# A change to a kernel

A Trainium2 kernel in raw Bass. Each change is traced through the code before it is run; then its result is given, and at the end why.

## The inputs

From the reference program:

~~~python
D_MODEL = 1024
BATCH = 1
SEQ = 512
DEPTH = 1
GMLP_WIDTH = 512
GMLP_GROUPS = 4
GMLP_GROUP_DIM = GMLP_WIDTH // GMLP_GROUPS
CHUNK = 128
ATTN_PATTERNS = ((128, 1), (512, 4), (2048, 16))
N_ATTN_GROUPS = len(ATTN_PATTERNS)
HEADS_PER_GROUP = 4
HEAD_DIM = 128
ATTN_GROUP_WIDTH = HEADS_PER_GROUP * HEAD_DIM
ATTN_WIDTH = N_ATTN_GROUPS * ATTN_GROUP_WIDTH
ROPE_DIM = HEAD_DIM // 4
ROPE_THETA = 500000.0
N_BRANCHES = 2
D_FF = 4 * D_MODEL
D_IN = 2 * GMLP_WIDTH + 3 * ATTN_WIDTH + N_BRANCHES * D_MODEL
NORM_EPS = 1e-6
MASK_VALUE = -1e30
DEPTH_2 = 2
CHUNK_2 = 64
N_MIXERS = 4
N_A = len(range(0, DEPTH_2, N_MIXERS))
N_B = len(range(1, DEPTH_2, N_MIXERS))
N_C = len(range(2, DEPTH_2, N_MIXERS))
N_D = len(range(3, DEPTH_2, N_MIXERS))
EPS = 1e-6
Q_BLOCK = 128
MLA_HEADS = 16
MLA_NOPE = 64
MLA_ROPE = 32
MLA_QK = MLA_NOPE + MLA_ROPE
MLA_V = 64
MLA_Q_RANK = 384
MLA_KV_RANK = 256
ROPE_BASE = 10000.0
ML_HEADS = 4
ML_QK = D_MODEL // 8
ML_V = D_MODEL // 4
def setup_inputs(seed=0):
    out = dict(first_inputs(seed))
    for name, value in second_inputs(seed + 1).items():
        if name != "x":
            out[name + "_2"] = value
    return out
def setup_inputs(seed=0):
    import zlib
    import numpy as np
    out = dict(_drawn_inputs(seed))
    spreads = {}
    factors = {'b_gate': 8.0,
     'ln_v_bias': 4.227,
     'norm_mix_2': 4.472,
     'norm_ffn_2': 3.105,
     'mla_q_norm_2': 8.0,
     'mla_kv_norm_2': 8.0,
     'mla_q_gain_2': 8.0,
     'mla_k_gain_2': 8.0,
     'mlstm_head_norm_2': 8.0}
    for name, (base, spread) in spreads.items():
        noise = np.random.default_rng([zlib.crc32(name.encode()), seed]).standard_normal(out[name].shape)
        drawn = base * np.exp(spread * noise) if base else spread * noise
        out[name] = __import__('jax').numpy.asarray(drawn.astype(out[name].dtype))
    for name, factor in factors.items():
        out[name] = (out[name] * factor).astype(out[name].dtype)
    return out
~~~

## The kernel

This version passes the check below. Parts that the changes do not touch are left out, as marked.

~~~python
from contextlib import ExitStack
import concourse.bass as bass
from concourse import mybir
P = 128
S = 512
D = 1024
NT = S // P
KD = D // P
UC = 2048
GW = 512
NG = 3
NH = 4
DH = 128
FF = 4 * D
FCH = 1024
NF = FF // FCH
# ... lines 17 to 31 left out
MUL, ADD, SUB, MAXOP, MINOP, BYP = ALU.mult, ALU.add, ALU.subtract, ALU.max, ALU.min, ALU.bypass
# ... lines 33 to 44 left out
    def __init__(self, pieces, groups, cols, held, slot, summed=None):
        self.pieces, self.groups, self.cols, self.held, self.slot, self.summed = pieces, groups, cols, held, slot, summed
class Chunk:
    def __init__(self, slots, order, beside):
        self.slots, self.order, self.beside = slots, order, beside
# ... lines 50 to 52 left out
INNER = ("P1", "P5", "P6", "P2", "P7", "P3", "P4")
LAST = ("P1", "P5", "P6", "P2", "P3", "P7", "P4")
# ... lines 55 to 59 left out
def plan_units(A):
    units, sums = [], [0]
# ... lines 62 to 101 left out
    def ffn(name, up, down):
# ... lines 103 to 105 left out
        for i in range(NF):
            slots = (3, b, 2, a) if i % 2 else (a, b, 2, 3)
# ... lines 108 to 116 left out
            order = LAST if i == NF - 1 else INNER
# ... lines 118 to 158 left out
    for _ in range(2):
        add(0, kpn(A["w_in"][0])[:, 0:1, 0:128])
    return units, at, chunks
def build(nc, A, out, stop_after=99):
    with ExitStack() as ctx:
        def sb(name, shape, dt=F32):
            return ctx.enter_context(nc.sbuf_tensor(name, shape, dt))
        def count(name):
            return Count(ctx.enter_context(nc.semaphore(name)))
        units, at, chunks = plan_units(A)
        ld_total, groups_total, release, per = [0] * len(units), [], [], [0, 0, 0, 0]
        beside_total = {}
# ... lines 171 to 179 left out
        while u < len(units):
# ... lines 181 to 186 left out
            ch = chunks[name[0]][i]
# ... lines 188 to 208 left out
        SCR = sb("scratch", [P, 16384])
# ... lines 210 to 224 left out
        w_ld = [ctx.enter_context(nc.semaphore(f"weights_landed{i}")) for i in range(4)]
        w_sum = ctx.enter_context(nc.semaphore("weight_sums_made"))
        w_hi = ctx.enter_context(nc.semaphore("weights_hi_made"))
        w_lo = ctx.enter_context(nc.semaphore("weights_lo_made"))
# ... lines 229 to 306 left out
        def raw(slot):
            return RAW[:, slot, :] if slot < 2 else SCR[:, 8192 + UC * (slot - 2):8192 + UC * (slot - 1)]
        def land(sp, u):
            for off, k, n, view, step in units[u].pieces:
# ... lines 311 to 315 left out
                sp.dma_start(slot, view).then_inc(w_ld[units[u].slot], 16)
        def load_unit(sp, u):
            if u >= 2:
                sp.wait_ge(w_lo, u - 1)
            land(sp, u)
        def split_hi(act, u):
            if units[u].summed is None:
                act.wait_ge(w_ld[units[u].slot], ld_total[u])
            else:
                act.wait_ge(w_sum, units[u].summed)
# ... lines 326 to 328 left out
            act.activation(WH[:, u % 2, 0:c], raw(units[u].slot)[:, 0:c], ACT.Copy).then_inc(w_hi, 1)
        def split_lo(dve, u):
            dve.wait_ge(w_hi, u + 1)
            c = units[u].cols
            dve.tensor_tensor(WL[:, u % 2, 0:c], raw(units[u].slot)[:, 0:c],
                              WH[:, u % 2, 0:c].bitcast(F32), SUB).then_inc(w_lo, 1)
        def loads(block, u0, u1):
            @block.sync
            def _(sp):
                for u in range(u0, u1):
                    load_unit(sp, u + 2)
# ... lines 340 to 364 left out
        def norm_halves(which, banks_a, banks_b, part, whole=False, apart=False, behind=False):
# ... lines 366 to 374 left out
            class Steps:
# ... lines 376 to 474 left out
                def lo_banks(dve, h, bs):
                    half = slice(2 * h * P, 2 * h * P + 2 * P)
                    for b in bs:
                        bank = (banks_a, banks_b)[h][b]
                        dve.wait_ge(thc.sem, thc.at(KD * h + 2 * b + 2))
                        for q in range(2):
                            k = 2 * b + q
                            dve.scalar_tensor_tensor(NTL[:, k, half], PS[:, bank, 2 * q * P:2 * q * P + 2 * P], col(which, k),
                                                     NTH[:, k, half].bitcast(F32), MUL, SUB).then_inc(tlc.sem, 1)
                @staticmethod
                def lo(dve, h):
                    half = slice(2 * h * P, 2 * h * P + 2 * P)
                    for b, bank in enumerate((banks_a, banks_b)[h]):
                        dve.wait_ge(thc.sem, thc.at(KD * h + 2 * b + 2))
                        for q in range(2):
                            k = 2 * b + q
                            dve.scalar_tensor_tensor(NTL[:, k, half], PS[:, bank, 2 * q * P:2 * q * P + 2 * P], col(which, k),
                                                     NTH[:, k, half].bitcast(F32), MUL, SUB).then_inc(tlc.sem, 1)
# ... lines 493 to 506 left out
        def gmlp(block):
# ... lines 508 to 526 left out
            def _(sp):
                sp.dma_start(X[:, 0, :], xv[:, 0, :]).then_inc(param.sem, 16)
                sp.dma_start(X[:, 1, :], xv[:, 1, :]).then_inc(x1_ld.sem, 16)
                sp.dma_start(IDENT[:, :], A["c_ident"]).then_inc(id_ld.sem, 16)
                w0 = units[0].pieces[0][3]
                raw0 = RAW[:, 0, :].rearrange("p (k n) -> p k n", k=4)
                sp.dma_start(raw0[:, 0:2, :], w0[:, 0:2, :]).then_inc(first_ld.sem, 16)
                sp.dma_start(raw0[:, 2:4, :], w0[:, 2:4, :]).then_inc(w_ld[0], 16)
                sp.dma_start(X[:, 2:4, :], xv[:, 2:4, :]).then_inc(x_ld.sem, 16)
                load_unit(sp, 1)
                for row, v in ((8 * C_PRE, A["norm_mix_pre"][0]), (8 * C_MLP, A["norm_mlp_pre"][0]),
                               (8 * C_N0, A["norm_mix_2"][0]), (8 * C_F0, A["norm_ffn_2"][0]),
                               (8 * C_N1, A["norm_mix_2"][1]), (8 * C_F1, A["norm_ffn_2"][1]),
                               (8 * C_HEAD, A["mlstm_head_norm_2"][0]), (8 * C_MISC, A["mla_q_norm_2"][0]),
                               (8 * C_MISC + 3, A["mla_kv_norm_2"][0]), (8 * C_GATE, A["b_gate"][0])):
                    n = v.shape[0] // P
                    sp.dma_start(ROWS[row:row + n, :], v.rearrange("(k p) -> k p", p=P)).then_inc(cols_ld.sem, 16)
                sp.dma_start(MRAW, A["c_masks"]).then_inc(c_cast.sem, 16)
                sp.dma_start(WS, A["w_spatial"][0].rearrange("g t s -> t g s")).then_inc(stage_ld.sem, 16)
                sp.dma_start(LG, A["ln_v_gain"][0:1, :].to_broadcast([P, GW])).then_inc(stage_ld.sem, 16)
                sp.dma_start(LB, A["ln_v_bias"][0:1, :].to_broadcast([P, GW])).then_inc(stage_ld.sem, 16)
                sp.dma_start(BS, A["b_spatial"].to_broadcast([P, 4, P])).then_inc(stage_ld.sem, 16)
                load_unit(sp, u0 + 2)
                sp.dma_start(CM[:, :, :], A["c_cm"]).then_inc(c_cast.sem, 16)
                sp.dma_start(MROPES, A["c_rope2"].rearrange("p c t f -> p (c t f)")).then_inc(gcol, 16)
                sp.wait_ge(cleared.sem, cleared.at(1))
                for j, name in enumerate(("mla_q_gain_2", "mla_k_gain_2")):
                    sp.dma_start(MGAINS[:, j, :], A[name][0:1, MNOPE:MQK].to_broadcast([P, MROPE])).then_inc(gcol, 16)
                    sp.dma_start(GC[0:MNOPE, j:j + 1], A[name][0:1, 0:MNOPE].rearrange("o p -> p o")).then_inc(gcol, 16)
                for u in range(u0 + 1, u0 + 4):
                    load_unit(sp, u + 2)
            @block.gpsimd
            def _(pool):
                for t in range(NT):
                    pool.wait_ge(ev.sem, ev.at(t + 1))
                    for c in range(NT):
                        pool.dma_start(VG[t::NT, c, :], VR[32 * c:32 * c + 32, t, :]).then_inc(v_ld.sem, 16)
            @block.tensor
            def _(pe):
# ... lines 566 to 574 left out
                def first_rows(pe, k):
# ... lines 576 to 578 left out
                    if k == 2:
                        pe.wait_ge(w_lo, u0 + 1)
# ... lines 581 to 588 left out
                pe.wait_ge(w_lo, u0 + 2)
# ... lines 590 to 603 left out
                for j in range(2):
                    pe.wait_ge(w_lo, u0 + 2 + j + 1)
# ... lines 606 to 616 left out
            def _(act):
# ... lines 618 to 628 left out
                act.wait_ge(w_ld[0], ld_total[0])
# ... lines 630 to 658 left out
            def _(dve):
# ... lines 660 to 668 left out
                dve.tensor_tensor(WL[:, 0, 0:UC // 2], RAW[:, 0, 0:UC // 2], WH[:, 0, 0:UC // 2].bitcast(F32), SUB).then_inc(first_lo.sem, 1)
# ... lines 670 to 672 left out
                dve.tensor_tensor(WL[:, 0, UC // 2:UC], RAW[:, 0, UC // 2:UC], WH[:, 0, UC // 2:UC].bitcast(F32), SUB).then_inc(w_lo, 1)
# ... lines 674 to 699 left out
                for t in range(NT):
                    mm = dve.tensor_scalar(VG[:, t, :], VG[:, t, :], mv[:, t, 0:1], rstd[:, t:t + 1], SUB, MUL)
# ... lines 702 to 717 left out
                for g in range(4):
                    dve.wait_ge(th.sem, th.at(g + 1))
                    dve.tensor_tensor(AL[:, g, :], TMP[:, g, :], AH[:, g, :].bitcast(F32), SUB).then_inc(tl.sem, 1)
# ... lines 721 to 726 left out
        def dilated(block, gated, drawn):
# ... lines 728 to 745 left out
            slots = ((0, 1, 2), (3, 4), (5, 6), (7, 8, 9))
# ... lines 747 to 767 left out
            def _(sp):
                sp.dma_start(COS, A["c_cos1"]).then_inc(stage_ld.sem, 16)
                sp.dma_start(SIN, A["c_sin1"]).then_inc(stage_ld.sem, 16)
                for u in range(u0, u0 + 5 * NH + 2):
                    load_unit(sp, u + 2)
            @block.gpsimd
            def _(pool):
                def values_in_row(h):
                    pool.wait_ge(ev.sem, ev.at(NFILL * (h + 1)))
                    if h:
                        pool.wait_ge(pvd.sem, pvd.at(NT * h))
                    for s in range(NT + 1):
                        i0, i1 = max(32 * s - 16, 0), min(32 * s + 16, P)
                        o = 64 if s == 0 else 0
                        pool.dma_start(VS[o:o + NT * (i1 - i0), s, :], VN[i0:i1, h % 2, :, 0:P]).then_inc((nat_v if s < 2 else nat_w).sem, 16)
                pool.wait_ge(gated.sem, gated.at(4))
                pool.memset(VS[0:64, 0, :], 0.0)
                pool.memset(VS[64:P, NT, :], 0.0).then_inc(cleared.sem, 1)
                pool.wait_ge(cleared.sem, cleared.at(1))
                values_in_row(0)
                for h in range(NH):
                    for t in range(NT):
                        pool.wait_ge(ond.sem, ond.at(NT * h + t + 1))
                        pool.dma_start(OS[32 * t:32 * t + 32, 2, :, sent(h)], OS[:, 0, t, sent(h)]).then_inc(nat_o.sem, 16)
                    if h + 1 < NH:
                        values_in_row(h + 1)
            @block.tensor
            def _(pe, joined=joined.copy(), tl=tl.copy()):
                def fill(h, f):
                    n, u = NFILL * h + f, u0 + 5 * h + unit_of(f)
                    if f % 2 == 0 or f > 5:
                        pe.wait_ge(w_lo, u + 1)
# ... lines 800 to 869 left out
                for h in range(NH):
                    more = h + 1 < NH
                    for t in range(NT):
                        scores(h, t)
                        if more:
                            fill(h + 1, slots[t][0])
                        else:
                            pe.wait_ge(w_lo, ug + t // 2 + 1)
# ... lines 878 to 880 left out
                        if more:
                            fill(h + 1, slots[t][1])
# ... lines 883 to 887 left out
                        if more and len(slots[t]) == 3:
                            fill(h + 1, slots[t][2])
                tail.append(lambda: heads(NH - 1))
            @block.scalar
            def _(act):
                def evac(h, f):
# ... lines 894 to 902 left out
                    elif f % 2:
# ... lines 904 to 916 left out
                for h in range(NH):
                    more = h + 1 < NH
                    for t in range(NT):
                        i = NT * h + t
                        act.wait_ge(smx.sem, smx.at(i + 1))
                        for b, w in enumerate((slice(0, 256), slice(256, 512))):
# ... lines 923 to 925 left out
                        if more:
                            evac(h + 1, slots[t][0])
# ... lines 928 to 933 left out
                        if h and t == 0:
                            if more:
                                evac(h + 1, slots[t][1])
                                store(h - 1)
                        if more:
                            for f in slots[t][2 if h and t == 0 else 1:]:
# ... lines 940 to 949 left out
            def _(dve):
# ... lines 951 to 966 left out
                def store(h):
                    dve.wait_ge(th.sem, th.at(h + 1))
                    dve.tensor_tensor(AL[:, 4 + h, :], PS[:, turn_bank(h), :], AH[:, 4 + h, :].bitcast(F32), SUB).then_inc(tl.sem, 1)
                def weighed(h):
# ... lines 971 to 973 left out
                    dve.tensor_tensor(EX, low.unsqueeze(1).to_broadcast([P, 2, NT]), OS[:, 1:3, :, stat(h)], SUB).then_inc(expo.sem, 1)
# ... lines 975 to 991 left out
                for h in range(NH):
                    more = h + 1 < NH
                    for t in range(NT):
                        i = NT * h + t
                        dve.wait_ge(sc.sem, sc.at(i + 1))
                        for c, m0 in enumerate(((2 * P, 0, 0, 4 * P)[t], 6 * P)):
# ... lines 998 to 1004 left out
                        if more and slots[t][0] in SPLIT_AT:
                            behind(h + 1, slots[t][0])
# ... lines 1007 to 1009 left out
                        if more:
                            if slots[t][1] in SPLIT_AT:
                                behind(h + 1, slots[t][1])
                        elif t % 2:
# ... lines 1014 to 1020 left out
                        if more and len(slots[t]) == 3:
                            behind(h + 1, slots[t][2])
# ... lines 1023 to 1033 left out
        def gates(block, last_head, gated, attended):
# ... lines 1035 to 1038 left out
            def _(sp):
                for u in range(u0 + 2, u0 + 12):
                    load_unit(sp, u + 2)
            @block.tensor
            def _(pe):
                n = 4
                for j in range(2):
                    for q in range(0 if j else 2, 4):
                        u = u0 + 6 * j + q
                        pe.wait_ge(w_lo, u + 1)
                        for c in range(2):
                            if n >= 8:
                                pe.wait_ge(ev.sem, ev.at(n - 8 + 1 if n - 8 < 8 else 8))
                            if n in (16, 20):
                                pe.wait_ge(v1.sem, v1.at(4 if n == 16 else 8))
                            if n == 5:
                                pe.wait_ge(ond.sem, ond.at(0))
                            if n == 6:
                                last_head()
                            if n == 7:
                                pe.wait_ge(attended.sem, attended.at(NH))
                            group_T(pe, u, c * P, 256, KD, n % 8, NTH, NTL)
                            n += 1
                    for b in range(2):
                        u = u0 + 6 * j + 4 + b
                        pe.wait_ge(w_lo, u + 1)
                        if j == 0:
                            pe.wait_ge((gated, attended)[b].sem, (gated.at(4), attended.at(NH))[b])
                        for c in range(4):
                            pe.wait_ge(ev.sem, ev.at(8 * j + 4 * b + c + 1))
                            group_T(pe, u, c * P, 512, 4, n % 8, AH, AL, k0=4 * b)
                            n += 1
            @block.scalar
            def _(act):
                act.wait_ge(ev.sem, ev.at(0))
                for j in range(2):
                    for q in range(4):
                        early = j == 0 and q < 2
                        if j or q == 3:
                            split_hi(act, u0 + 6 * j + q + 1)
                        for c in range(2):
                            n = 16 * j + 2 * q + c
                            act.wait_ge(gemm, gb + n + 1)
                            b, d = q // 2, 2 * (q % 2) + c
                            if j and b:
                                act.wait_ge(v1.sem, v1.at(12))
                            act.activation(SG[:, 2 if b else j, d, :], SG[:, 0, d, :] if early else PS[:, n % 8, :], ACT.Sigmoid,
                                           bias=col(C_GATE + b, 4 * j + d)).then_inc(ev.sem, 1)
                    split_hi(act, u0 + 6 * j + 5)
                    split_hi(act, u0 + 6 * j + 6)
                act.wait_ge(gemm, gb + 24)
                for k in range(KD):
                    act.wait_ge(v1.sem, v1.at(8 + k + 1 if k < 4 else 16 + 2 * (k - 4) + 2))
                    act.activation(NTH[:, k, :], SG[:, k // 4, k % 4, :], ACT.Copy).then_inc(th.sem, 1)
                    if k == KD - 2:
                        split_hi(act, u0 + 13)
            @block.vector
            def _(dve):
# ... lines 1097 to 1103 left out
                def lo(k):
                    dve.wait_ge(th.sem, th.at(k + 1))
                    dve.tensor_tensor(NTL[:, k, :], SG[:, k // 4, k % 4, :], NTH[:, k, :].bitcast(F32), SUB).then_inc(tl.sem, 1)
# ... lines 1107 to 1140 left out
        def out_product(block, name, gain, banks, nxt, srch, srcl, ready, early, freed, ahead=0):
# ... lines 1142 to 1153 left out
            def _(sp):
                if gain is not None:
                    sp.dma_start(G, gain.to_broadcast([P, D])).then_inc(stage_ld.sem, 16)
                for u in range(u0, u0 + 4):
                    load_unit(sp, u + 2)
            @block.tensor
            def _(pe):
# ... lines 1161 to 1172 left out
                for step in early:
# ... lines 1174 to 1177 left out
                    pe.wait_ge(w_lo, u0 + j + 1)
# ... lines 1179 to 1182 left out
                pe.wait_ge(w_lo, u0 + 3)
# ... lines 1184 to 1186 left out
                pe.wait_ge(w_lo, u0 + 4)
# ... lines 1188 to 1192 left out
                if gain is None:
                    nxt.turned(pe, 0)
                part(3, 2, 4, KD)
                if gain is not None:
# ... lines 1197 to 1199 left out
            def _(act):
# ... lines 1201 to 1211 left out
                if gain is not None:
# ... lines 1213 to 1241 left out
            def _(dve):
# ... lines 1243 to 1260 left out
                if gain is not None:
# ... lines 1262 to 1291 left out
            if gain is not None:
# ... lines 1293 to 1298 left out
        def ffn(block, name, gain, up_banks, banks, norm, came, nxt, whole_in, last=False):
            u0 = at[name]
            gb = groups_total[u0 - 1]
            parts = chunks[name]
# ... lines 1303 to 1310 left out
            def acc_row(t):
                if gain is None:
# ... lines 1313 to 1319 left out
            ended = 14 * (NF - 1) + 6
# ... lines 1321 to 1323 left out
            summed = hsum.copy()
# ... lines 1325 to 1328 left out
            def taken(i, p, t):
                if gain is None and i == NF - 1 and p > 2:
# ... lines 1331 to 1333 left out
            def _(sp):
                for i, ch in enumerate(parts):
                    v = u0 + 11 * i
                    pos = {what: v + 4 + p for p, what in enumerate(ch.order)}
# ... lines 1338 to 1344 left out
                    else:
                        before = {what: v - 7 + p for p, what in enumerate(parts[i - 1].order)}
                        sp.wait_ge(w_lo, before["P2"] + 1)
                        sp.wait_ge(w_sum, units[before["P4"]].summed)
                        land(sp, v)
                        sp.wait_ge(w_lo, before["P7"] + 1)
                        land(sp, v + 1)
                        sp.wait_ge(w_lo, before["P3"] + 1)
                        land(sp, v + 2)
                        sp.wait_ge(w_lo, before["P4"] + 1)
                        land(sp, v + 3)
                    sp.wait_ge(w_lo, v + 1)
                    land(sp, pos["P1"])
                    sp.wait_ge(w_lo, v + 2)
                    sp.dma_start(raw(ch.slots[1]).rearrange("p (k n) -> p k n", k=4), ch.beside).then_inc(w_ld[ch.slots[1]], 16)
                    sp.wait_ge(w_lo, v + 3)
                    land(sp, pos["P3"])
                    sp.wait_ge(w_lo, pos["P5"] + 1)
                    land(sp, pos["P2"])
                if gain is not None:
                    sp.wait_ge(fl.sem, fl.at(16 * NF))
                    sp.dma_start(G, gain.to_broadcast([P, D])).then_inc(stage_ld.sem, 16)
                sp.wait_ge(w_lo, pos["P2"] + 1)
                sp.wait_ge(w_sum, units[pos["P4"]].summed)
                land(sp, u0 + 11 * NF)
                sp.wait_ge(w_lo, pos["P7"] + 1)
                land(sp, u0 + 11 * NF + 1)
                if last:
                    for ts in ((0, 1), (2, 3)):
                        for b in range(2):
                            for t in ts:
                                sp.wait_ge(res.sem, res.at(added[b][t]))
                                sp.dma_start(by_end(out[0].rearrange("(p t) d -> p t d", t=NT), b, t), by_end(X, b, t)).then_inc(stored.sem, 16)
# ... lines 1378 to 1386 stand in the diff
                        pool.tensor_tensor(by_end(TMP, 0, t), acc_half(side(0, t), t), G[:, 512 * side(0, t):512 * side(0, t) + 512], MUL).then_inc(qp.sem, 1)
            @block.tensor
            def _(pe):
                def up_half(d, c, h, k0=0, k1=KD):
                    u, half = u0 + d, slice(2 * h * P, 2 * h * P + 2 * P)
                    for k in range(k0, k1):
                        if d == c == 0:
                            norm.ready(h)(pe, k)
                        w = slice(c * P + k * 256, c * P + k * 256 + P)
# ... lines 1396 to 1399 left out
                def up_tile(i, f):
                    u = u0 + 11 * i + f // 2
                    if f % 2 == 0:
                        pe.wait_ge(w_lo, u + 1)
                    if f > 3:
                        pe.wait_ge(fr.sem, fr.at(8 * i + f - 4 + 1))
                    elif f > 1:
# ... lines 1407 to 1419 left out
                def product(i, p, between=None):
                    what = parts[i].order[p]
                    u = u0 + 11 * i + 4 + p
                    stands, place, begins, _, _ = PRODUCTS[what]
                    pe.wait_ge(w_lo, u + 1)
                    for t in range(2):
                        if t and between:
                            between()
                        if what in BEHIND:
                            pe.wait_ge(*taken(i, parts[i].order.index(BEHIND[what]), t))
                        elif place == "Y":
                            pe.wait_ge(fr.sem, fr.at(8 * i + 4 + t + 1))
                        elif i:
                            pe.wait_ge(*taken(i - 1, parts[i - 1].order.index("P4" if place == "W" else "P3"), t))
                        for k in range(4):
                            if t == 0 and what == "P1":
                                pe.wait_ge(fl.sem, fl.at(16 * i + 4 * k + 1))
                            elif t == 0 and k == 3:
# ... lines 1438 to 1442 left out
                pe.wait_ge(w_lo, u0 + 1)
# ... lines 1444 to 1447 left out
                pe.wait_ge(w_lo, u0 + 2)
# ... lines 1449 to 1456 left out
                for i in range(NF):
                    for f in range(0 if i else 4, 8):
                        up_tile(i, f)
                    for p in range(7):
                        product(i, p, (lambda: nxt.turned(pe, 0)) if nxt and i == NF - 1 and p == 6 else None)
            @block.scalar
            def _(act):
# ... lines 1464 to 1477 left out
                def sums_hi(i, j):
                    n = 4 * i + j
                    for b in range(2):
                        act.wait_ge(summed.sem, summed.at(4 * n + 3 + b))
# ... lines 1482 to 1508 left out
                for i in range(NF):
# ... lines 1510 to 1522 left out
                    if i < NF - 1:
# ... lines 1524 to 1527 left out
                if gain is not None:
# ... lines 1529 to 1543 left out
                elif nxt:
# ... lines 1545 to 1560 left out
            def _(dve):
                def first_tile(i, j):
# ... lines 1563 to 1567 left out
                    dve.tensor_tensor(ST[:, 2, :], h[:, 0:256], h[:, 256:512], SUB).then_inc(summed.sem, 1)
                    dve.wait_ge(fh.sem, fh.at(4 * n + 1))
                    dve.tensor_tensor(A1L[:, j, :], h[:, 0:256], A1H[:, j, :].bitcast(F32), SUB).then_inc(fl.sem, 1)
                def second_tile(i, j):
# ... lines 1572 to 1574 left out
                    dve.tensor_tensor(ST[:, 0, :], a[:, 256:512], b[:, 256:512], ADD).then_inc(summed.sem, 1)
                    dve.wait_ge(summed.sem, summed.at(4 * n + 2))
                    dve.tensor_tensor(ST[:, 1, :], ST[:, 0, :], a[:, 0:256], SUB).then_inc(summed.sem, 1)
                    dve.wait_ge(summed.sem, summed.at(4 * n + 3))
                    dve.tensor_tensor(ST[:, 3, :], b[:, 0:256], ST[:, 1, :], SUB).then_inc(summed.sem, 1)
                def second_lo(i, j):
                    n = 4 * i + j
                    dve.wait_ge(fh.sem, fh.at(4 * n + 2))
                    dve.tensor_tensor(A2L[:, j, :], H[:, n % 2, 1, :], A2H[:, j, :].bitcast(F32), SUB).then_inc(fl.sem, 1)
                def sums_lo(i, j, b):
# ... lines 1585 to 1611 stand in the diff
                    dve.wait_ge(gemm, product_done(i, p, t))
                    z, src = acc_half(d, 2 * r + t), PS[:, bank_of[place][t], :]
                    if gain is not None and i == 0 and what in ("P1", "P5", "P6", "P4"):
                        dve.tensor_copy(z, src).then_inc(acc.sem, 1)
                    else:
                        dve.tensor_tensor(z, src, z, ADD).then_inc(taken(i, p, t)[0], 1)
                def scaled(b, t):
                    dve.wait_ge(acc.sem, acc.at(ended + added[b][t]))
                    d = side(b, t)
# ... lines 1621 to 1637 left out
                for i in range(NF):
# ... lines 1639 to 1641 left out
                    for j in range(4):
# ... lines 1643 to 1647 left out
                        second_tile(i, j)
                        if j == 3:
                            sums_lo(i, j, 0)
                            second_lo(i, j)
                            sums_lo(i, j, 1)
                            continue
                        second_lo(i, j)
                        if i + j:
# ... lines 1656 to 1676 stand in the diff
                    dve.wait_ge(stage_ld.sem, stage_in.at(16))
                    scaled(0, 0)
                    scaled(0, 1)
                    split_lo(dve, v + 9)
                    mean(0)
                    add(i, 4, 0)
                    add(i, 4, 1)
                    split_lo(dve, v + 10)
# ... lines 1685 to 1698 left out
                elif nxt:
# ... lines 1700 to 1720 left out
            fr.passed(8 * NF); fs.passed(8 * NF); fh.passed(16 * NF); fl.passed(16 * NF); hsum.passed(16 * NF)
            acc_s.passed(14 * NF if gain is not None else ended)
            if gain is not None:
# ... lines 1724 to 1729 left out
        def mla_down(block, norm, came, banks, banks2):
# ... lines 1731 to 1741 left out
            def _(sp):
                for u in range(u0, u0 + 3):
                    load_unit(sp, u + 2)
            @block.gpsimd
            def _(pool):
                pool.wait_ge(kr_c.sem, kr_c.at(NT))
                pool.wait_ge(tp.sem, tp.at(3))
                for t in range(NT):
                    for c in range(NT):
                        pool.dma_start(KR[t::NT, c, :], KRR[32 * c:32 * c + 32, t, :]).then_inc(kr_ld.sem, 16)
            @block.tensor
            def _(pe):
# ... lines 1754 to 1762 left out
                pe.wait_ge(w_lo, u0 + 1)
                rows(0, 0, norm.ready(0))
                rows(0, 1)
                pe.wait_ge(w_lo, u0 + 2)
# ... lines 1767 to 1773 left out
                pe.wait_ge(w_lo, u0 + 3)
# ... lines 1775 to 1784 left out
            def _(act):
                def squared(t):
                    act.wait_ge(gemm, gb + 8 + 2 * (t // 2) + 2)
                    act.activation(JUNK[:, 1536 + 256 * t:1792 + 256 * t], PS[:, banks2[t // 2], 256 * (t % 2):256 * (t % 2) + 256],
                                   ACT.Square, accum_out=s0[:, 4 + t:5 + t]).then_inc(sq.sem, 1)
                for t in (0, 1):
                    norm.row_sum(act, t)
                norm.hi(act, 1)
                for t in (2, 3):
                    act.wait_ge(res_in.sem, res_in.at(t + 1))
                    norm.row_sum(act, t)
                norm.row_roots(act)
                split_hi(act, u0 + 2)
                for t in range(NT):
                    act.wait_ge(gemm, cq_done[t])
                    act.activation(JUNK[:, 384 * t:384 * t + 384], PS[:, banks[t], 0:QR], ACT.Square,
                                   accum_out=s0[:, t:t + 1]).then_inc(sq.sem, 1)
                act.wait_ge(ms.sem, ms.at(1))
                act.activation(root[:, 0:4], m0[:, 0:4], ACT.Sqrt).then_inc(rt.sem, 1)
                split_hi(act, u0 + 3)
                squared(0)
                squared(1)
                for k in range(3):
                    act.wait_ge(tp.sem, tp.at(k + 1))
                    act.activation(in_place(AH[:, k, :]), by_tile(PS[:, banks[k], :]), ACT.Copy, scale=col(C_MISC, k)).then_inc(th.sem, 1)
                squared(2)
                squared(3)
                act.wait_ge(ms.sem, ms.at(2))
                act.activation(root[:, 4:8], m0[:, 4:8], ACT.Sqrt).then_inc(rt.sem, 1)
            @block.vector
            def _(dve):
                norm.lo(dve, 1)
                norm.row_means(dve)
                norm.row_factors(dve)
                split_lo(dve, u0 + 2)
                dve.wait_ge(sq.sem, sq.at(4))
                dve.wait_ge(norm.means_made.sem, norm.means_made.at(2))
                dve.wait_ge(norm.factor_made.sem, norm.factor_made.at(1))
                dve.scalar_tensor_tensor(m0[:, 0:4], s0[:, 0:4], 1.0 / QR, norm.eps, MUL, ADD).then_inc(ms.sem, 1)
                dve.wait_ge(rt.sem, rt.at(1))
                dve.reciprocal(rstd[:, 0:4], root[:, 0:4]).then_inc(rs.sem, 1)
                dve.wait_ge(rs.sem, rs.at(1))
                for t in range(NT):
                    dve.tensor_scalar(CQ[:, t, :], PS[:, banks[t], 0:QR], rstd[:, t:t + 1], None, MUL).then_inc(xn.sem, 1)
                    dve.tensor_scalar(KRR[:, t, :], PS[:, banks[t], QR:QR + MROPE], norm.factor[:, t:t + 1], None, MUL).then_inc(kr_c.sem, 1)
                split_lo(dve, u0 + 3)
                for k in range(3):
                    dve.wait_ge(th.sem, th.at(k + 1))
                    dve.scalar_tensor_tensor(in_place(AL[:, k, :]), by_tile(PS[:, banks[k], :]), col(C_MISC, k),
                                             in_place(AH[:, k, :].bitcast(F32)), MUL, SUB).then_inc(tl.sem, 1)
                dve.wait_ge(sq.sem, sq.at(8))
                dve.scalar_tensor_tensor(m0[:, 4:8], s0[:, 4:8], 1.0 / KVR, norm.eps, MUL, ADD).then_inc(ms.sem, 1)
                dve.wait_ge(rt.sem, rt.at(2))
                dve.reciprocal(rstd[:, 4:8], root[:, 4:8]).then_inc(rs.sem, 1)
                dve.wait_ge(rs.sem, rs.at(2))
                for t in range(NT):
                    dve.tensor_scalar(CKV[:, t, :], PS[:, banks2[t // 2], 256 * (t % 2):256 * (t % 2) + 256],
                                      rstd[:, 4 + t:5 + t], None, MUL).then_inc(xn.sem, 1)
# ... lines 1843 to 1845 left out
        def mla(block, CKV, banks):
# ... lines 1847 to 1890 left out
            order = fills[0] + fills[1] + heads01
            for n in range(MH):
                for slot in jobs_at(n):
                    order += slot
            order.append(("out", MH // 2 - 1))
            idx = {job: m for m, job in enumerate(order)}
            emptied, turned = [], []
            e = x = 0
            for job in order:
# ... lines 1900 to 1907 left out
            def _(sp):
                for u in range(u0, u0 + 8):
                    load_unit(sp, u + 2)
            @block.tensor
            def _(pe, ev=ev.copy(), tl=tl.copy(), pex=pex.copy(), a1=a1.copy(), pte=pte.copy(), ond=ond.copy(), fs=fs.copy(), ropes=ropes.copy()):
                def job(what):
                    m = idx[what]
                    same = [i for i in range(m) if bank(i) == bank(m)]
                    if same:
                        last = same[-1]
                        pe.wait_ge(ev.sem, ev.at(emptied[last]))
                        if order[last][0] == "out":
                            pe.wait_ge(tl.sem, tl.at(order[last][1] + 1))
                    kind = what[0]
                    if kind == "q":
# ... lines 1923 to 1925 left out
                        pe.wait_ge(w_lo, ua + 1)
                        group_N(pe, ua, 0, 384, 384, 3, PS[:, bank(m), 0:384], what[2], AH, AL)
                    elif kind == "kv":
# ... lines 1929 to 1931 left out
                        pe.wait_ge(w_lo, ub + 1)
                        group_N(pe, ub, 0, 512, 512, 2, PS[:, bank(m), :], what[2], AH, AL, k0=3)
                    elif kind == "tr":
# ... lines 1935 to 1950 left out
                def scores(n):
                    pe.wait_ge(ev.sem, ev.at(emptied[idx[("tr", 1, n)]]))
                    for i, t in enumerate(ORDER):
# ... lines 1954 to 1959 left out
                def turn(n, c):
# ... lines 1961 to 1963 left out
                    elif n:
                        pe.wait_ge((pte, a1)[c].sem, (pte.at(2 * n), a1.at(n))[c])
                    for i, (t, j) in enumerate(CHUNKS[c]):
                        mm = pe.transpose(PS[:, 4 if c == 1 else 3, i * P:i * P + P], SB[:, off[t] + j * P:off[t] + j * P + P], IDENT[:, :])
                    mm.then_inc(ptr.sem, 1)
                def values(n):
                    if n:
                        pe.wait_ge(ond.sem, ond.at(n))
                    for t in ORDER:
                        if t == 2:
                            pe.wait_ge(a1.sem, a1.at(n + 1))
                        elif t != 0:
# ... lines 1976 to 1980 left out
                for m, what in enumerate(fills[0] + fills[1] + heads01):
# ... lines 1982 to 2007 left out
            def _(act):
                def empty(what):
# ... lines 2010 to 2015 left out
                    elif what[0] == "kv":
# ... lines 2017 to 2021 left out
                    elif what[0] == "out":
# ... lines 2023 to 2028 left out
                def squares(g, j):
# ... lines 2030 to 2032 left out
                    elif g:
# ... lines 2034 to 2039 left out
                def exps(n):
                    for i, t in enumerate(ORDER):
# ... lines 2042 to 2103 left out
            def _(pool):
                for g in range(2, 4):
                    pool.wait_ge(xn.sem, xn.at(g + 1))
                    pool.wait_ge(ms.sem, ms.at(3 * g + 1))
                    pool.wait_ge(ev.sem, ev.at(emptied[idx[("kv", g, NT - 1)]]))
                    k = QKB[:, g % 2, 1536:3072]
                    pool.tensor_tensor(SQ, k, k, MUL).then_inc(sq.sem, 1)
            @block.vector
            def _(dve):
# ... lines 2113 to 2130 left out
                def rotate(g, j):
# ... lines 2132 to 2136 left out
                    dve.tensor_tensor(x[:, :, :, 0:16], RT[:, 0, :, :, 0:16], RT[:, 1, :, :, 16:32], SUB).then_inc(ropes.sem, 1)
# ... lines 2138 to 2163 left out
                def out_lo(pair):
                    m = idx[("out", pair)]
                    dve.wait_ge(ev.sem, ev.at(emptied[m]))
                    dve.tensor_tensor(by_residue(NTL[:, pair, :]), in_order(PS[:, bank(m), :]),
                                      by_residue(NTH[:, pair, :].bitcast(F32)), SUB).then_inc(tl.sem, 1)
                dve.memset(ONES, 1.0).then_inc(cleared.sem, 1)
                split_lo(dve, u0 + 1)
                for k in range(2):
                    dve.wait_ge(th.sem, ckv_hi.at(k + 1))
                    dve.scalar_tensor_tensor(in_place(AL[:, 3 + k, :]), by_tile(PS[:, banks[k], :]), col(C_MISC, 3 + k),
                                             in_place(AH[:, 3 + k, :].bitcast(F32)), MUL, SUB).then_inc(tl.sem, 1)
# ... lines 2175 to 2179 left out
                for j in range(2):
                    for q, (c, f) in enumerate(((0, 0), (0, 1), (1, 1), (1, 0))):
# ... lines 2182 to 2236 left out
            def freed(pe, j, t):
                if j == 0 and t < 3:
                    pe.wait_ge(masked.sem, masked.at(4 * MH))
                elif j == 0:
                    pe.wait_ge(made.sem, made.at(MH // 2 - 1))
            return tail, lambda pe, k: pe.wait_ge(made.sem, made.at(k + 1)), freed, (bank(len(order) - 2), bank(len(order) - 1))
        def mlstm(block, norm, came, banks):
# ... lines 2244 to 2265 left out
            order = [("f", 0, f) for f in range(4)] + [("v", 0, 0), ("v", 0, 1)] + [("f", 0, f) for f in (4, 5)]
            for h in range(LH):
                more = h + 1 < LH
                order += [("f", h + 1, f) for f in range(2) if more]
                order += [("out", 2 * h - 2 + i) for i in range(2) if h]
                ahead = 0 if h else 1
                order += [("f", h + 1, f) for f in range(2, 2 + ahead) if more]
                order += [("v", h + 1, i) for i in range(2) if more]
                order += [("f", h + 1, f) for f in range(2 + ahead, 6) if more]
            order += [("out", 2 * LH - 2 + i) for i in range(2)]
            idx = {job: m for m, job in enumerate(order)}
            bank_of = [2 + job[2] if job[0] == "v" else banks[m] if m < 4 else m % 2 for m, job in enumerate(order[:-2])] + [6, 7]
            emptied = [sum(1 for job in order[:m + 1] if job[0] != "out") for m in range(len(order))]
            turned = [sum(1 for job in order[:m + 1] if job[0] == "v") for m in range(len(order))]
# ... lines 2280 to 2282 left out
            def _(sp):
                sp.dma_start(WR, A["mlstm_w_if_2"][0].rearrange("(k p) n -> p k n", p=P)).then_inc(stage_ld.sem, 16)
                for c in range(2):
                    sp.dma_start(BI[c], A["mlstm_b_if_2"][0:1, LH * c:LH * c + LH].rearrange("o n -> n o")).then_inc(stage_ld.sem, 16)
                for u in range(u0, u0 + 12):
                    load_unit(sp, u + 2)
            @block.gpsimd
            def _(pool):
                pool.wait_ge(v1.sem, v1.at(6))
                pool.dma_start(ROWS_OUT, RA).then_inc(row_st.sem, 16)
                pool.wait_ge(row_st.sem, row_st.at(16))
                for h in range(LH):
                    pool.dma_start(ROWS[h], ROWS_OUT[h:h + 1, :].to_broadcast([P, S])).then_inc(row_ld.sem, 16)
            @block.tensor
            def _(pe, ev=ev.copy(), drained=drained.copy(), xn=xn.copy(), smk=smk.copy(), pte=pte.copy(), rs=rs.copy(), ond=ond.copy()):
                def freed(m):
                    same = [n for n in range(m) if bank_of[n] == bank_of[m]]
                    if same:
                        n = same[-1]
                        if order[n][0] == "out":
                            pe.wait_ge(drained.sem, drained.at(order[n][1] + 1))
# ... lines 2304 to 2315 left out
                def job(what):
# ... lines 2317 to 2319 left out
                    if what[0] == "f":
                        h, f = what[1:]
                        u = u0 + 3 * h + f // 2
                        pe.wait_ge(w_lo, u + 1)
# ... lines 2324 to 2327 left out
                    elif what[0] == "v":
# ... lines 2329 to 2370 left out
                pe.wait_ge(w_lo, u0 + 1)
# ... lines 2372 to 2374 left out
                pe.wait_ge(w_lo, u0 + 2)
# ... lines 2376 to 2419 left out
            def _(act):
                def empty(what):
                    m = idx[what]
                    bank = PS[:, bank_of[m], :]
                    if what[0] == "f":
# ... lines 2425 to 2430 left out
                        elif f < 4:
# ... lines 2432 to 2452 left out
                for c, row in enumerate((GI, LF)):
# ... lines 2454 to 2469 left out
                for h in range(LH):
                    more = h + 1 < LH
                    for i, t in enumerate(S_AT):
# ... lines 2473 to 2514 left out
            def _(dve):
# ... lines 2516 to 2521 left out
                def out_lo(k):
                    dve.wait_ge(th.sem, th.at(k + 1))
                    dve.tensor_tensor(AL[:, k, :], OT[:, k % 2, :], AH[:, k, :].bitcast(F32), SUB).then_inc(tl.sem, 1)
# ... lines 2525 to 2528 left out
                for c in range(2):
                    mm = dve.tensor_tensor(WFL[:, :, 32 * c:32 * c + LH], WR[:, :, LH * c:LH * c + LH],
                                           WFH[:, :, 32 * c:32 * c + LH].bitcast(F32), SUB)
# ... lines 2532 to 2680 left out
        return (np.arange(S, dtype=np.float32)[:, None] * inv[None, :]).astype(np.float64)
# ... lines 2682 to 2717 left out
~~~

## The check

Each version is built for the chip and then run in the instruction-level simulator with its race detector on. The run must end, and the outputs must be finite and agree with the reference within bounds. A version can fail by a data race, a semaphore race, a deadlock, NaN or inf, wrong values, a read of memory that it has not written, or a refusal by the build. The simulator fills memory that was never written with NaN and refuses most reads of bytes that still belong to an earlier tile.

## Change 1, to the kernel above

~~~diff
--- before.py
+++ after.py
@@ -1378,9 +1378,33 @@
                     sp.wait_ge(stored.sem, stored.at(16 * 2 * NT))
                     sp.wait_ge(w_ld[0], ld_total[len(units) - 1 - (len(units) - 1) % 2])
                     sp.wait_ge(w_ld[1], ld_total[len(units) - 1 - len(units) % 2])
-            if gain is not None:
-                @block.gpsimd
-                def _(pool):
+            @block.gpsimd
+            def _(pool):
+                def weight_sum(i, nth):
+                    ch, v = parts[i], u0 + 11 * i
+                    r0, r1, r2, r3 = (raw(s) for s in ch.slots)
+                    at_p = {what: v + 4 + p for p, what in enumerate(ch.order)}
+                    n0 = units[at_p["P5"]].summed - 1
+                    if nth == 1:
+                        pool.wait_ge(w_ld[ch.slots[0]], ld_total[at_p["P1"]])
+                        pool.wait_ge(w_ld[ch.slots[1]], beside_total[name, i])
+                        pool.wait_ge(w_lo, v + 4)
+                        pool.tensor_tensor(r3, r1, r0, SUB).then_inc(w_sum, 1)
+                    elif nth == 2:
+                        pool.wait_ge(w_ld[ch.slots[2]], ld_total[at_p["P3"]])
+                        pool.wait_ge(w_sum, n0 + 1)
+                        pool.tensor_tensor(r1, r2, r1, SUB).then_inc(w_sum, 1)
+                    elif nth == 3:
+                        pool.wait_ge(w_lo, at_p["P1"] + 1)
+                        pool.tensor_tensor(r0, r2, r3, SUB).then_inc(w_sum, 1)
+                    else:
+                        pool.wait_ge(w_ld[ch.slots[3]], ld_total[at_p["P2"]])
+                        pool.wait_ge(w_lo, at_p["P6"] + 1)
+                        pool.tensor_tensor(r0, r3, r0, SUB).then_inc(w_sum, 1)
+                for i in range(NF):
+                    for nth in range(1, 5):
+                        weight_sum(i, nth)
+                if gain is not None:
                     pool.wait_ge(stage_ld.sem, stage_in.at(16))
                     for t in (2, 3):
                         pool.wait_ge(acc.sem, acc.at(ended + added[0][t]))
@@ -1585,27 +1609,6 @@
                     dve.wait_ge(fh.sem, fh.at(16 * i + 4 * j + 3 + b))
                     s = slice(2 * b, 2 * b + 2)
                     dve.tensor_tensor(SL[:, j, s, :], ST[:, s, :], SH[:, j, s, :].bitcast(F32), SUB).then_inc(fl.sem, 1)
-                def weight_sum(i, nth):
-                    ch, v = parts[i], u0 + 11 * i
-                    r0, r1, r2, r3 = (raw(s) for s in ch.slots)
-                    at_p = {what: v + 4 + p for p, what in enumerate(ch.order)}
-                    n0 = units[at_p["P5"]].summed - 1
-                    if nth == 1:
-                        dve.wait_ge(w_ld[ch.slots[0]], ld_total[at_p["P1"]])
-                        dve.wait_ge(w_ld[ch.slots[1]], beside_total[name, i])
-                        dve.wait_ge(w_lo, v + 4)
-                        dve.tensor_tensor(r3, r1, r0, SUB).then_inc(w_sum, 1)
-                    elif nth == 2:
-                        dve.wait_ge(w_ld[ch.slots[2]], ld_total[at_p["P3"]])
-                        dve.wait_ge(w_sum, n0 + 1)
-                        dve.tensor_tensor(r1, r2, r1, SUB).then_inc(w_sum, 1)
-                    elif nth == 3:
-                        dve.wait_ge(w_lo, at_p["P1"] + 1)
-                        dve.tensor_tensor(r0, r2, r3, SUB).then_inc(w_sum, 1)
-                    else:
-                        dve.wait_ge(w_ld[ch.slots[3]], ld_total[at_p["P2"]])
-                        dve.wait_ge(w_lo, at_p["P6"] + 1)
-                        dve.tensor_tensor(r0, r3, r0, SUB).then_inc(w_sum, 1)
                 def add(i, p, t):
                     what = parts[i].order[p]
                     _, place, _, r, d = PRODUCTS[what]
@@ -1656,21 +1659,13 @@
                             split_lo(dve, v + 2 + j)
                         sums_lo(i, j, 0)
                         sums_lo(i, j, 1)
-                        if j == 1:
-                            weight_sum(i, 1)
-                            weight_sum(i, 2)
-                        if j == 2:
-                            weight_sum(i, 3)
                     for p in range(7 if i < NF - 1 else 3):
                         if p:
                             split_lo(dve, v + 5 + p)
-                        if p == 3:
-                            weight_sum(i, 4)
                         for t in range(2):
                             add(i, p, t)
                 i = NF - 1
                 split_lo(dve, v + 8)
-                weight_sum(i, 4)
                 add(i, 3, 0)
                 add(i, 3, 1)
                 if gain is not None:
~~~

### Trace

1. The diff, hunk by hunk.
- Hunk 1: the `@block.gpsimd` body of `ffn` becomes unconditional and gains `weight_sum(i, nth)` on `pool`, run for i in 0..3 and nth in 1..4, ahead of the existing gain work. It touches the raw slots r0..r3 (`RAW[:, 0:2, :]`, `SCR[:, 8192:12288]`) and the semaphores `w_ld[0..3]`, `w_lo` and `w_sum`.
- Hunk 2: the same function is removed from the `dve` body.
- Hunk 3: the five call sites on `dve` go: sums 1 and 2 at `j == 1`, sum 3 at `j == 2`, sum 4 at `p == 3` and after `split_lo(dve, v + 8)` in the last chunk.

2. Operands. `raw(slot)` returns fp32 views of `RAW` or `SCR`, both SBUF, shape [128, 2048], starting at partition 0. The Trainium skill, "GPSIMD Engine Reference", bars only PSUM for this engine and covers `tensor_tensor` on it. `pool.tensor_tensor(SQ, k, k, MUL)` has the same form. No allocation grows, and the fp32 subtraction yields the same values.

3. Unit numbers, relative to `v = u0 + 11 * i`. Units v..v+3 are the up weights; products sit at `v + 4 + p`.
- INNER (i = 0, 1, 2): P1 v+4, P5 v+5, P6 v+6, P2 v+7, P7 v+8, P3 v+9, P4 v+10.
- LAST (i = 3): the same up to P2, then P3 v+8, P7 v+9, P4 v+10.
- The waits name the slots: P1 lands in r0, `beside` in r1, P3 in r2, P2 in r3.
- Sum 1 writes r3 and counts n0+1 (P5). Sum 2 writes r1, n0+2. Sum 3 writes r0, n0+3. Sum 4 writes r0, n0+4.
- The lines that map units to sums are left out. Sum 4's wait on `at_p["P6"] + 1` before overwriting r0 fits P6 = sum 3, and the loader's `w_lo >= before["P7"] + 1` before `land(sp, v + 1)` fits P7 = sum 2.
- With n0 = 0 for chunk 0 of the first `ffn`, the counts are 1..4, then 5..8, 9..12 and 13..16.

4. Sum 1, `r3 = r1 - r0`. Both inputs have their landing waits. Is r3 still being read as up unit v+3? `pool.wait_ge(w_lo, v + 4)` passes only after `split_lo(v+3)`, which itself follows `w_hi >= v + 4`. Both readers of that slot are done.

5. Sum 2, `r1 = r2 - r1`. It overwrites r1, which sum 1 read: `pool.wait_ge(w_sum, n0 + 1)` orders that. r2 has `w_ld[ch.slots[2]]`. Up unit v+1 left r1 before the `beside` load, by `sp.wait_ge(w_lo, v + 2)`.

6. Sum 3, `r0 = r2 - r3`, has one wait: `pool.wait_ge(w_lo, at_p["P1"] + 1)`, value v+5.
- It reads r3 from sum 1 and overwrites r0, which sum 1 read. Is sum 1 known complete? The engine already passed `w_sum >= n0 + 1` in sum 2, so yes.
- It reads r2, whose landing wait was passed in sum 2.
- P1's hi and lo splits read r0; `w_lo >= v + 5` covers both.
- Sum 2 may still be in flight. It writes r1 and reads r2; sum 3 touches r0, r2 (read) and r3, so the pair shares only a read.

7. Sum 4, `r0 = r3 - r0`. It reads and overwrites sum 3's r0 without a `w_sum` wait of its own. `w_lo >= v + 7` means `split_lo(P6)` finished, which followed `split_hi(P6)`, which waits `act.wait_ge(w_sum, units[u].summed)` for sum 3. The chain carries the order. r3 now holds P2, covered by `w_ld[ch.slots[3]]`.

8. The loader against the moved readers. On `dve` each `w_lo` increment came behind the sums issued earlier in that queue; now `w_lo` says something about a sum only through `split_hi`'s `w_sum` wait. Landings tested:
- `land(pos["P1"])` into r0 waits `w_lo >= v + 1`. The earlier pool accesses belong to chunk i−1, and `sp.wait_ge(w_sum, units[before["P4"]].summed)` already covers all four.
- `land(pos["P3"])` into r2 and the `beside` load into r1 follow the same wait.
- `land(sp, v)` for i ≥ 1 reuses the slot of old r3 (for odd i, `slots = (3, b, 2, a)`, so new r0 is slot 3). Sum 4 reads it, and the `w_sum` wait just quoted closes it. The tail repeats this with `units[pos["P4"]].summed`.
- `land(v + 2)` into slot 2, read by sums 2 and 3, comes after that same wait, count n0+4.

9. A further landing: `sp.wait_ge(w_lo, pos["P5"] + 1)` then `land(sp, pos["P2"])`, writing r3. Who read r3 last? P5's splits, and sum 3, `pool.tensor_tensor(r0, r2, r3, SUB)`.
- The loader's wait is `w_lo >= v + 6`: `split_lo(P5)` done. That needs `w_hi >= v + 6`, so `split_hi(P5)`, which waits for `w_sum >= n0 + 1` only.
- Sum 3 counts n0+3. For chunk 0 the loader has evidence of count 1, and any earlier `w_sum` wait of its own concerns an earlier chunk.
- Before the change, sum 3 was issued on `dve` at `j == 2`. `split_lo(dve, v + 2 + j)` at j = 2 splits v+4, and the `p` loop starts at `split_lo(dve, v + 6)`, so P5's split (v+5) falls in the j = 3 trip, after sum 3 in the Vector queue. The Trainium skill, "PSUM — Partial Sum Buffer", gives that queue as strict FIFO, and several Vector instructions lay between. The exact line of that split is left out.
- After the change, sum 3 is released by `w_lo >= v + 5` and runs on another engine. Does anything make `split_lo(P5)` wait for it? `split_lo` waits only on `w_hi`. The first wait on count n0+3 is `split_hi(P6)`, unit v+6, which leads to `w_lo = v + 7`, one past what the loader needs.
- So the DMA write of P2 into r3 (`SCR[:, 10240:12288]` for chunk 0, slot 3) and the pool read of r3 in sum 3 have no chain between them. The gap exists in every chunk of every `ffn`, first at i = 0.

10. Deadlock. Sum 1 needs `w_lo >= v + 4` and two landings gated by v+1 and v+2. Sum 2 needs a landing gated by v+3. Sum 3 needs v+5; P1 is a landed unit, not a sum. Sum 4 needs v+6 and v+7, which depend on sums 1 and 3. Every arrow points backward. The gain work follows sum 4 of chunk 3 and waits on `acc`, which no pool wait precedes in a cycle.

11. Semaphores. `w_sum` now has the pool as its single incrementer, in the former order 1, 2, 3, 4 per chunk, so each count keeps its meaning. The removed `dve` waits on `w_ld` guarded only the sums' own reads; `split_lo` reaches landed data through `w_hi` and `split_hi`'s `w_ld` wait.

12. Weighing. Build, counts and progress hold. One pair is unordered on every schedule: sum 3's read of r3 against the landing of P2. The race detector should report it in chunk 0 of the first `ffn`. Wrong values in P6 and P4 are possible only if the slower pool loses in time, so they rank second. The forecast is a data race.

Verdict before the run: it fails with a data race (chance of passing: 6 in 100).

### Result

The version failed with a data race.

~~~text
RaceCondition: Single-core race (core 0)
WRITE(scratch) without proper synchronization with prior op READ(scratch) which is Pool instruction #62, but this WRITE is only synchronized with Pool instructions through #60. The current op is SDMA packets on HWDGE queue of SP (qSPDynamicHW) engines 0,1,2,3,4,5,6,7,8,9,10,11,12,13,14,15 (#104 on engine 0).
Prior Instruction I-3915 :  PL TensorTensor wait:S[weights_lo_made]>=45 out=[dt.float32@raw_weights_set:[[4096, 128], [1, 2048]]] in=[dt.float32@scratch_set+8192:[[16384, 128], [1, 2048]], dt.float32@scratch_set+10240:[[16384, 128], [1, 2048]]] op=AluOpType.subtract  update:S[weight_sums_made]++1
Current Instruction I-3844 :  SP DMACopy wait:S[weights_lo_made]>=46 out=[dt.float32@scratch_set+10240:[[16384, 128], [512, 4], [1, 512]]] in=[dt.float32@in_w_down_dram_set+131072:[[1024, 128], [262144, 4], [1, 512]]] queue=qSPDynamicHW mode=Copy oob_is_err=True cce_op=AluOpType.bypass single_packet=False ant_dge_precooked=True  update:S[weights_landed3]+=16
~~~

## Trying a fix

Step 9 found it: Pool #62 is sum 3, released at `weights_lo_made` 45, reading `scratch_set+10240`; the P2 landing waits only for 46, hence Pool is known through #60. The loader must count sum 3, `units[pos["P5"]].summed + 2`; waiting there leaves the sums on Pool.

~~~diff
--- before.py
+++ after.py
@@ -1361,4 +1361,5 @@
                     land(sp, pos["P3"])
                     sp.wait_ge(w_lo, pos["P5"] + 1)
+                    sp.wait_ge(w_sum, units[pos["P5"]].summed + 2)
                     land(sp, pos["P2"])
                 if gain is not None:
~~~

Count n0+3 needs sums 1 to 3 complete, so P2 lands in r3 after its last reader. Sum 3 needs only `w_lo >= v + 5` and earlier landings, so no cycle forms. Sum 4 follows the P2 landing, so its increment is ordered after the new wait. The other landings already have `w_sum` evidence. What remains is a hidden dependence on the old Vector order in a left-out line, a modest risk. Chance of passing: 88 in 100.

The patched version passed the check.

The run confirms that waiting for count n0+3 removes the reported race and closes no cycle; the patched version was not run on a chip. It cures the fault and gives up the overlap of P2's landing with the third sum. The forecast's "The other landings already have `w_sum` evidence" is too wide for chunk 0 of the first `ffn`: the landings of P1, `beside` and P3 print no `w_sum` wait before them, and no earlier sum is printed that would need one. In a later `ffn` the previous tail's wait on `units[pos["P4"]].summed` stands before them in the loader's order.

## Why change 1 failed

The rule is the message's: a DMA write must be synchronized with an earlier read of the same bytes by another engine. The Trainium skill, "Trainium Architecture — The Big Picture", says the engines synchronize only through semaphores and calls unsynchronized access to the same memory a real hazard, so a chip could compute the third weight sum from partly overwritten bytes (not run). Before the change, Vector queue order likely covered the loader's wait; the line of P5's split is not printed.

The trace in hindsight. The gap was found in step 9, and the message bears it out.

Step 8's first bullet is wrong for chunk 0: there the quoted wait on `before["P4"]` is not run, and in a later `ffn` the earlier pool accesses belong to the previous `ffn`, whose tail wait covers them.

Step 3's mapping of P6 to the third sum rested on left-out lines, as did step 9's placing of P5's split at j = 3 and its "several Vector instructions lay between", which the printed lines do not show. The patched version counts from P5, as `weight_sum` does, so it does not test the P6 mapping directly. Its pass supports, in the simulator only, the closures of steps 7, 8, 10 and 11; step 7's closure needs that mapping, and step 8's needs P4 to be the fourth sum, which also rests on left-out lines.

To carry over. When an instruction that reads a weight slot moves to another engine, list each later write to that slot, DMA refills included, and check that its waits still imply that the moved instruction has finished, by its own count or by a chain of waits that includes it. A count raised by the old engine no longer covers it by queue order alone.
